# A change to a kernel

A Trainium2 kernel in raw Bass. Each change is traced through the code before it is run; then its result is given, and at the end why.

## The inputs

From the reference program:

~~~python
D_MODEL = 1024
BATCH = 1
SEQ = 256
DEPTH = 2
ATTN_HEADS = 8
HEAD_DIM = 64
ATTN_WIDTH = ATTN_HEADS * HEAD_DIM
CONV_GROUPS = 8
CONV_WIDTH = D_MODEL - ATTN_WIDTH
CONV_KERNEL = 31
MIX_IN = 3 * ATTN_WIDTH + 2 * CONV_WIDTH
ROPE_THETA = 10000.0
MOBA_BLOCK = 256
MOBA_TOPK = 3
MOBA_Q_CHUNK = 32
PEER_HEADS = 8
PEER_NKEYS = 128
PEER_EXPERTS = PEER_NKEYS * PEER_NKEYS
PEER_QDIM = 256
PEER_HALF = PEER_QDIM // 2
PEER_TOPK = 16
PEER_TOK_CHUNK = 128
DEEPNORM_ALPHA = (2 * DEPTH) ** 0.25
DEEPNORM_BETA = (8 * DEPTH) ** -0.25
LN_EPS = 1e-5
kernel_name = "hymba_moba_conformer_peer_deepnorm"
_drawn_inputs = setup_inputs
def setup_inputs(seed: int = 0) -> dict:
    key = jax.random.key(seed)
    ks = jax.random.split(key, 16)
    f32 = jnp.float32
    x = jax.random.normal(ks[0], (BATCH, SEQ, D_MODEL), f32)
    col_scale = jnp.concatenate([
        jnp.ones((2 * ATTN_WIDTH,), f32),
        jnp.full((ATTN_WIDTH,), DEEPNORM_BETA, f32),
        jnp.ones((2 * CONV_WIDTH,), f32)])
    w_in = jax.random.normal(ks[1], (DEPTH, D_MODEL, MIX_IN), f32) * D_MODEL ** -0.5 * col_scale
    conv_w = jax.random.normal(ks[2], (DEPTH, CONV_KERNEL, CONV_WIDTH), f32) * CONV_KERNEL ** -0.5
    conv_b = 0.01 * jax.random.normal(ks[3], (DEPTH, CONV_WIDTH), f32)
    conv_ln_g = 1.0 + 0.01 * jax.random.normal(ks[4], (DEPTH, CONV_WIDTH), f32)
    conv_ln_b = 0.01 * jax.random.normal(ks[5], (DEPTH, CONV_WIDTH), f32)
    w_out = jax.random.normal(ks[6], (DEPTH, D_MODEL, D_MODEL), f32) * D_MODEL ** -0.5 * DEEPNORM_BETA
    ln1_g = 1.0 + 0.01 * jax.random.normal(ks[7], (DEPTH, D_MODEL), f32)
    ln1_b = 0.01 * jax.random.normal(ks[8], (DEPTH, D_MODEL), f32)
    peer_wq = jax.random.normal(ks[9], (DEPTH, D_MODEL, PEER_HEADS * PEER_QDIM), f32) * D_MODEL ** -0.5
    peer_keys = jax.random.normal(ks[10], (DEPTH, PEER_HEADS, 2, PEER_NKEYS, PEER_HALF), f32) * PEER_HALF ** -0.5
    peer_u = jax.random.normal(ks[11], (DEPTH, PEER_EXPERTS, D_MODEL), f32) * D_MODEL ** -0.5
    peer_v = jax.random.normal(ks[12], (DEPTH, PEER_EXPERTS, D_MODEL), f32) * DEEPNORM_BETA
    ln2_g = 1.0 + 0.01 * jax.random.normal(ks[13], (DEPTH, D_MODEL), f32)
    ln2_b = 0.01 * jax.random.normal(ks[14], (DEPTH, D_MODEL), f32)
    return {"x": x, "w_in": w_in, "conv_w": conv_w, "conv_b": conv_b,
            "conv_ln_g": conv_ln_g, "conv_ln_b": conv_ln_b, "w_out": w_out,
            "ln1_g": ln1_g, "ln1_b": ln1_b, "peer_wq": peer_wq, "peer_keys": peer_keys,
            "peer_u": peer_u, "peer_v": peer_v, "ln2_g": ln2_g, "ln2_b": ln2_b}
def setup_inputs(seed=0):
    import zlib
    import numpy as np
    out = dict(_drawn_inputs(seed))
    spreads = {}
    factors = {'conv_b': 2.841, 'conv_ln_g': 3.419, 'conv_ln_b': 3.476}
    for name, (base, spread) in spreads.items():
        noise = np.random.default_rng([zlib.crc32(name.encode()), seed]).standard_normal(out[name].shape)
        drawn = base * np.exp(spread * noise) if base else spread * noise
        out[name] = __import__('jax').numpy.asarray(drawn.astype(out[name].dtype))
    for name, factor in factors.items():
        out[name] = (out[name] * factor).astype(out[name].dtype)
    return out
~~~

## The kernel

This version passes the check below. Parts that the changes do not touch are left out, as marked.

~~~python
from contextlib import ExitStack
import numpy as np
import concourse.bass as bass
from concourse import mybir
P = 128
SEQ, D, DEPTH = 256, 1024, 2
HEADS, DH = 8, 64
AW = HEADS * DH
CW = D - AW
TAPS = 31
PH, NK, TOPK = 8, 128, 16
HC = 2 * PH
# ... lines 13 to 29 left out
RING = 4
# ... lines 31 to 40 left out
WHI_LEAD, WLO_LEAD = 2, 1
# ... lines 42 to 45 left out
TABLE_BLOCKS = 6
# ... lines 47 to 59 left out
TURNS = NK // RING
# ... lines 61 to 74 left out
MATCH_SUMS = 4
V_TILES = NK // 2
V_GROUPS = V_TILES // RING
V_TURN = TURNS - V_GROUPS
V_RAW_GROUPS, V_SLOTS = 3, 4
V_RAW = V_RAW_GROUPS * RING
V_AHEAD = 2
# ... lines 82 to 86 left out
WIDE_SUMS = WIDE * TOPK
SUMS = WIDE_SUMS + (TOPK - WIDE) * NARROW
assert (WIDE + 1) * (NARROW + 1) > TOPK
# ... lines 90 to 94 left out
        self.one = (self.sem, unit)
# ... lines 96 to 115 left out
def build(nc, x_in, stream, keys_t, conv_p, ln_p, rope, causal, x1_dram, out):
# ... lines 117 to 120 left out
    ds = bass.ds
    ctx = ExitStack()
    with ctx:
# ... lines 124 to 168 left out
        ws = place("w_split", [P, RING, 2, SEQ], f32r, at=xt_at)
# ... lines 170 to 178 left out
        gate_slots = ((tables_1, gate_tables("_2u", act + (NK - TABLE_BLOCKS) * SEQ * 4)),
# ... lines 180 to 219 left out
        top_iu = inside("top_index_u", t0 + 2048, [P, TT, HC, TOPK], u32)
        sg_rest = inside("topk_rest", t0 + 4096, [P, TT, TOP_GROUPS, NK])
        top_v = inside("top_values", t0 + 9216, [P, TT, HC, TOPK])
        top_i = inside("top_index", t0 + 11264, [P, TT, HC, TOPK])
        best_v = inside("best_values", t0 + 13312, [P, TT, PH, TOPK])
        best_c = inside("best_places", t0 + 14336, [P, TT, PH, TOPK], u32)
        gate = inside("gates", t0 + 15360, [P, TT, PH, TOPK])
        comb = inside("pair_sums", t0, [P, PAIR_HEADS * TT, SUMS])
        comb_rest = inside("pair_sums_rest", t0 + 4096, [P, PAIR_HEADS * TT, SUMS])
        matched = inside("matched_keys", 77824, [P, TOPK, TT * PH, 2, TOPK], f16)
        key_sums = inside("key_sums", 77824 + MATCH_SUMS * 1024, [P, MATCH_SUMS, 2, TT, PH * TOPK],
                          f16)
        def late(name, n, dt=f32):
            return inside(name, s_at + 1024 * n, [P, TT, PH, TOPK], dt)
# ... lines 234 to 236 left out
        places = inside("row_and_column", s_at, [P, TT * PH, 2, TOPK])
# ... lines 238 to 258 left out
        raw_in = [signal(f"raw_in{j}", (TILES - HALF_TILES - V_TILES) // RING, 16)
# ... lines 260 to 327 left out
        whi_done, wlo_done = signal("w_hi_done", NK), signal("w_lo_done", NK)
# ... lines 329 to 341 left out
        def v_place(m):
            n = V0 + V_TILES + m
# ... lines 344 to 364 left out
        def _(sp):
            def load(turn, rows, j):
                sp.wait_ge(*lo_done[j](0, turn))
                sp.dma_start(raw[:, j, :], stream[ds((RING * rows + j) * P, P), :])\
# ... lines 369 to 376 left out
            for layer in range(DEPTH):
# ... lines 378 to 380 left out
                sp.dma_start(conv_sb[:, :, :], conv_p[ds(layer * P, P), :]).then_inc(*conv_in.one)
                for s in range(SHIFTS):
                    column = (CT - SHIFTED) * PER_CHUNK + s
                    sp.dma_start(four_taps[s * STRIP:(s + 1) * STRIP, :, :],
                                 conv_p[ds(layer * P, P),
# ... lines 386 to 389 left out
                with sp.Fori(first + 1, first + attn) as turn:
                    for j in range(RING):
                        load(turn, turn, j)
                def load_half(f):
                    sp.dma_start(raw_of(f), stream[ds((layer * TILES + WQ0 + f) * P, P), :])\
# ... lines 395 to 414 left out
                def load_v(m):
                    n = V0 + V_TILES + m
                    if m < V_RAW:
                        sp.wait_ge(*wlo_done(layer, 8 + RING * (m + 1)))
                    else:
                        sp.wait_ge(*lo_done[n % RING](layer, (n - V_RAW) // RING + 1))
                    sp.dma_start(v_raw_of(m), stream[ds((layer * TILES + n) * P, P), :])\
                      .then_inc(*v_in[m // 2 % (V_RAW // 2)].one)
                slow = V_TILES - 2 * V_RAW
                with sp.Fori(first + V0 // RING, first + (V0 + slow) // RING) as turn:
                    for j in range(RING):
                        load(turn, turn, j)
                for m in range(slow, V_TILES):
# ... lines 428 to 431 left out
                for m in range(V_RAW, V_TILES):
                    load_v(m)
                if layer + 1 < DEPTH:
                    for j in range(RING):
                        before = V0 + V_TILES - RING + j
                        sp.wait_ge(*lo_done[j](layer, before // RING + 1))
                        sp.dma_start(raw[:, j, :], stream[ds(((layer + 1) * TILES + j) * P, P), :])\
# ... lines 439 to 447 left out
        def _(pool):
# ... lines 449 to 456 left out
            nc.gpsimd.affine_select(out=ident[:, :], in_=ident[:, :], compare_op=ALU.not_equal,
                                    fill=1.0, base=0, pattern=[[-1, P]], channel_multiplier=1)\
              .then_inc(*consts_made.one)
            def diagonal(s):
                return ident[:, s * STRIP:(s + 1) * STRIP]
            pool.wait_ge(*consts_made(0, 1))
            nc.gpsimd.tensor_tensor(strip_sum[:, :], diagonal(0), diagonal(1), ALU.add)\
              .then_inc(*strips_summed.one)
            pool.wait_ge(*strips_summed(0, 1))
            nc.gpsimd.tensor_tensor(strip_part[:, :], strip_sum[:, :], diagonal(2), ALU.add)\
              .then_inc(*strips_summed.one)
            pool.wait_ge(*strips_summed(0, 2))
            nc.gpsimd.tensor_tensor(strip_sum[:, :], strip_part[:, :], diagonal(3), ALU.add)\
              .then_inc(*strips_summed.one)
            for layer in range(DEPTH):
                def unit_to_half(q):
                    slot = slice(q % UNIT_SLOTS, q % UNIT_SLOTS + 1)
                    pool.wait_ge(*bound_made(layer, q + 1))
                    nc.gpsimd.tensor_scalar(whole_number(to_half[:, slot]),
                                            whole_number(bound[:, slot]), -1.0, float(191 << 23),
                                            ALU.mult, ALU.add).then_inc(*unit_made.one)
                unit_to_half(0)
                pool.wait_ge(*peaks_found(layer, 2))
                nc.gpsimd.tensor_scalar(w_unit[:, 0:1], x_peak[:, 0:1], x_peak[:, 1:2], LEAST,
                                        ALU.add, ALU.max).then_inc(*w_made.one)
                nc.gpsimd.tensor_scalar(x_peak[:, 2:3], x_peak[:, 0:1], LN_REACH, x_peak[:, 1:2],
                                        ALU.mult, ALU.add).then_inc(*x_unit.one)
                pool.wait_ge(*x_unit(layer, 1))
                nc.gpsimd.tensor_scalar(x_peak[:, 3:4], x_peak[:, 2:3], LEAST, None, ALU.max)\
                  .then_inc(*x_unit.one)
                pool.wait_ge(*x_power(layer, 1))
                nc.gpsimd.tensor_scalar(whole_number(x_peak[:, 5:6]), whole_number(x_peak[:, 4:5]),
                                        -1.0, float(268 << 23), ALU.mult, ALU.add)\
                  .then_inc(*x_unit.one)
                nc.gpsimd.tensor_scalar(x_peak[:, 6:7], x_peak[:, 4:5], 2.0 ** -15, None,
                                        ALU.mult).then_inc(*x_unit.one)
                pool.wait_ge(*x_unit(layer, 4))
                nc.gpsimd.tensor_scalar(x_peak[:, 7:8], whole_number(x_peak[:, 6:7]),
                                        float(-63 << 23), None, ALU.add).then_inc(*x_unit.one)
                pool.wait_ge(*x_unit(layer, 5))
                for q in range(UNITS):
                    if q:
                        unit_to_half(q)
                    slot = slice(q % UNIT_SLOTS, q % UNIT_SLOTS + 1)
                    nc.gpsimd.tensor_scalar(whole_number(from_half[:, slot]),
                                            whole_number(bound[:, slot]), x_peak[:, 7:8], None,
                                            ALU.add).then_inc(*back_made.one)
                pool.wait_ge(*reach_made(layer, 1))
                nc.gpsimd.tensor_scalar(w_unit[:, 3:4], whole_number(w_unit[:, 1:2]), -1.0,
                                        float(309 << 23), ALU.mult, ALU.add).then_inc(*w_made.one)
                pool.wait_ge(*u_top(layer, 1))
                pool.wait_ge(*w_made(layer, 2))
                nc.gpsimd.tensor_scalar(w_unit[:, 4:5], whole_number(w_unit[:, 2:3]), -1.0,
                                        w_unit[:, 3:4], ALU.mult, ALU.add).then_inc(*w_made.one)
                pool.wait_ge(*w_made(layer, 3))
                nc.gpsimd.tensor_scalar(whole_number(w_unit[:, 5:6]), w_unit[:, 4:5],
                                        float(250 << 23), float(1 << 23), ALU.min, ALU.max)\
                  .then_inc(*w_made.one)
                pool.wait_ge(*w_made(layer, 4))
                nc.gpsimd.tensor_scalar(w_unit[:, 6:7], w_unit[:, 5:6], 1.0 / GATE_UNIT, None,
                                        ALU.mult).then_inc(*w_made.one)
# ... lines 518 to 529 stand in the diff
                        w_half[:, b % RING, 0, :], ALU.subtract).then_inc(*wlo_done.one)
                def v_scale(g):
                    if g == 0:
                        pool.wait_ge(*w_made(layer, 6))
                    pool.wait_ge(*v_bound_made(layer, g + 1))
                    nc.gpsimd.tensor_scalar(whole_number(v_to_half[:, v_slot(g)]),
                                            whole_number(v_bound[:, v_slot(g)]), -1.0,
                                            float(191 << 23), ALU.mult, ALU.add)\
                      .then_inc(*v_made.one)
# ... lines 539 to 552 stand in the diff
                            v_scale(g)
        @block.scalar
        def _(act):
            act.wait_ge(*consts_made(0, 1))
            for _ in range(RING):
                act.sem_inc(gelu_done.sem, 1)
            for layer in range(DEPTH):
                def head(turn, j, following=False):
                    turn, j = turn + j // RING, j % RING
                    after = 0
                    if following:
                        after = (HALF_TILES + V_TILES) // RING
                    elif turn >= WQ0 // RING:
                        after = HALF_TILES // RING
                    act.wait_ge(*raw_in[j](layer, turn - after + 1))
                    act.wait_ge(*tile_used(layer, RING * turn + (j - RING + 1)))
                    nc.scalar.activation(hi[:, j, :], raw[:, j, :], ACT.Copy).then_inc(*hi_done.one)
                def slot_of(f):
                    return slice(f // 2 % UNIT_SLOTS, f // 2 % UNIT_SLOTS + 1)
                def half_head(f):
                    n = WQ0 + f
                    act.wait_ge(*unit_made(layer, f // 2 + 1))
                    act.wait_ge(*tile_used(layer, n - RING + 1 if f else WO0))
                    nc.scalar.activation(half_parts(n)[:, 0, :], raw_of(f), ACT.Copy,
                                         scale=to_half[:, slot_of(f)]).then_inc(*hi_done.one)
                def square(q):
                    if q:
                        act.wait_ge(*squared(layer, q))
                    act.wait_ge(*unit_loaded(layer, q))
                    nc.scalar.activation(unread[:, :, :], raw_unit(q), ACT.Square,
                                         accum_out=squares[:, q % 2:q % 2 + 1])\
                      .then_inc(*squared.one)
                def next_head(f):
                    if f < HALF_TILES:
                        half_head(f)
                    else:
                        head(0, WQ0 + f)
                def x_head(layer, done, t, c):
                    act.wait_ge(*xt_ps(layer, done + 2 * t + c + 1))
                    src = ring_banks[2 * t + c][:, :].rearrange("p (k t) -> p k t", k=4)
                    here = slice(4 * c, 4 * c + 4), 0, slice(t * P, (t + 1) * P)
                    if done:
                        act.wait_ge(*x_unit(layer, 4))
                        nc.scalar.activation(xt_half[:, here[0], here[1], here[2]], src, ACT.Copy,
                                             scale=x_peak[:, 5:6]).then_inc(*xt_hi.one)
                    else:
                        nc.scalar.activation(xt[:, here[0], here[1], here[2]], src, ACT.Copy)\
                          .then_inc(*xt_hi.one)
                def root(which, t):
                    act.wait_ge(*ln_meaned(layer, TT * which + t + 1))
                    nc.scalar.activation(ln_spare[:, :], res[:, t, :], ACT.Square,
                                         bias=ln_mean[:, t:t + 1],
                                         accum_out=ln_squares[:, t:t + 1])\
                      .then_inc(*ln_squared.one)
                    act.wait_ge(*ln_squared(layer, TT * which + t + 1))
                    nc.scalar.activation(ln_std[:, t:t + 1], ln_squares[:, t:t + 1], ACT.Sqrt,
                                         scale=1.0 / D, bias=eps[:, :]).then_inc(*ln_root.one)
                if layer == 0:
                    act.wait_ge(*eps_made(0, 1))
                if layer == 0:
                    head(0, AG0)
# ... lines 614 to 676 left out
                act.dma_start(ln1_g[:, :], ln_p[ds(layer * 4, 1), :].to_broadcast([P, D]))\
                   .then_inc(*ln1_in.one)
                act.dma_start(ln1_b[:, :], ln_p[ds(layer * 4 + 1, 1), :].to_broadcast([P, D]))\
# ... lines 680 to 755 left out
                act.dma_start(keys_sb[:, :, :], keys_t[ds(layer * P, P), :]).then_inc(*keys_in.one)
# ... lines 757 to 849 left out
                def w_head(i, j):
                    i, j = i + j // RING, j % RING
                    act.wait_ge(*tile_used(layer, RING * i + (V0 + j - RING + 1)))
                    nc.scalar.activation(ws[:, j, 0, :], h[:, ds(i * (RING * SEQ) + j * SEQ, SEQ)],
                                         ACT.Copy).then_inc(*whi_done.one)
                def first_w_heads():
                    act.wait_ge(*w_done(layer, GROUPS))
                    act.wait_ge(*squared(layer, UNITS))
                    for b in range(WHI_LEAD):
                        nc.scalar.activation(ws[:, b, 0, :], h[:, b * SEQ:(b + 1) * SEQ],
                                             ACT.Copy).then_inc(*whi_done.one)
# ... lines 861 to 871 left out
                def half_w_head(b):
                    act.wait_ge(*tile_used(layer, V0 + b - RING + 1))
                    nc.scalar.activation(w_half[:, b % RING, 0, :], h[:, b * SEQ:(b + 1) * SEQ],
                                         ACT.Copy).then_inc(*whi_done.one)
# ... lines 876 to 888 left out
                def v_window(i, j):
# ... lines 890 to 894 left out
                    if b + HI_LEAD < V_TILES:
                        head(0, V0 + b + HI_LEAD)
                    elif b + HI_LEAD < NK:
                        half_v_head(b + HI_LEAD - V_TILES)
                    if b + WHI_LEAD == V_TILES:
                        act.wait_ge(*w_done(layer, 2 * GROUPS))
                    if b + WHI_LEAD < V_TILES:
# ... lines 902 to 904 left out
                    g = i - (V_TURN - V_AHEAD)
                    if j < 2 and g < V_GROUPS:
                        v_square(g, j)
                with act.Fori(0, V_TURN - V_AHEAD) as i:
                    v_turn(i)
                for i in range(V_TURN - V_AHEAD, V_TURN):
# ... lines 911 to 915 left out
                act.wait_ge(*wlo_done(layer, SEG))
                act.wait_ge(*g_ps(layer, 2 * GROUPS))
                act.dma_start(ln2_g[:, :], ln_p[ds(layer * 4 + 2, 1), :].to_broadcast([P, D]))\
                   .then_inc(*ln2_in.one)
                act.dma_start(ln2_b[:, :], ln_p[ds(layer * 4 + 3, 1), :].to_broadcast([P, D]))\
                   .then_inc(*ln2_in.one)
                for i in range(V_TURN, TURNS):
# ... lines 923 to 932 left out
        def _(dve):
# ... lines 934 to 946 left out
            for layer in range(DEPTH):
                step = Steps(dve, dve_steps, layer * DVE_STEPS, DVE_STEPS)
                def rest(turn, j):
                    turn, j = turn + j // RING, j % RING
                    dve.wait_ge(*hi_done(layer, RING * turn + (j + 1)))
                    vec.tensor_tensor(lo[:, j, :], raw[:, j, :], hi[:, j, :].bitcast(f32),
                                      ALU.subtract).then_inc(*lo_done[j].one)
# ... lines 954 to 960 left out
                def half_rest(f):
# ... lines 962 to 964 left out
                    vec.scalar_tensor_tensor(here[:, 1, :], raw_of(f), to_half[:, slot:slot + 1],
                                             here[:, 0, :], ALU.mult, ALU.subtract)\
# ... lines 967 to 973 left out
                def half_v_rest(m):
                    n, g, slot = v_place(m)
                    dve.wait_ge(*hi_done(layer, n + 1))
                    vec.scalar_tensor_tensor(half_w[:, slot, 1, :], v_raw_of(m),
                                             v_to_half[:, v_slot(g)], half_w[:, slot, 0, :],
                                             ALU.mult, ALU.subtract).then_inc(*lo_done[slot].one)
# ... lines 980 to 988 left out
                def v_sums_out(g, t):
                    done = 2 * TT * (g + 1)
                    if t == 0:
                        dve.wait_ge(*tile_used(layer, V0 + V_TILES + RING * (g + 1)))
                        if g < 0:
                            dve.wait_ge(*wlo_done(layer, SEG))
# ... lines 995 to 1000 left out
                    for c in range(2):
# ... lines 1002 to 1004 left out
                        else:
                            vec.scalar_tensor_tensor(here, src, v_back[:, v_slot(g)], here,
                                                     ALU.mult, ALU.add).then_inc(*v_out.one)
                def add_x(t, before):
                    dve.wait_ge(*x1_back(layer, TT))
                    dve.wait_ge(*v_out(layer, before))
                    vec.scalar_tensor_tensor(v_sum[:, t, :], x[:, t, :], ALPHA, v_sum[:, t, :],
                                             ALU.mult, ALU.add).then_inc(*x_added.one)
# ... lines 1013 to 1017 left out
                def x_rests(done):
                    for t, c in ((0, 0), (0, 1), (1, 0), (1, 1)):
                        dve.wait_ge(*xt_hi(layer, done + 2 * t + c + 1))
                        src = ring_banks[2 * t + c][:, :].rearrange("p (k t) -> p k t", k=4)
                        if done:
                            here = xt_half[:, 4 * c:4 * c + 4, :, t * P:(t + 1) * P]
                            vec.scalar_tensor_tensor(here[:, :, 1, :], src, x_peak[:, 5:6],
                                                     here[:, :, 0, :], ALU.mult, ALU.subtract)\
                               .then_inc(*xt_lo.one)
                        else:
                            here = xt[:, 4 * c:4 * c + 4, :, t * P:(t + 1) * P]
                            vec.tensor_tensor(here[:, :, 1, :], src, here[:, :, 0, :].bitcast(f32),
                                              ALU.subtract).then_inc(*xt_lo.one)
                def layer_norm(which, gain, shift, last):
                    halves = [slice(c * HALF, (c + 1) * HALF) for c in range(2)]
                    def summed(t, c):
                        cols, sums = halves[c], acc_banks[2 * t + c][:, :]
                        if which:
                            step(vec.scalar_tensor_tensor(
                                res[:, t, cols], sums, v_back[:, v_slot(V_GROUPS - 1)],
                                v_sum[:, t, cols], ALU.mult, ALU.add,
                                accum_out=ln_sum[:, 2 * t + c:2 * t + c + 1]))
                        else:
                            step(vec.scalar_tensor_tensor(
                                res[:, t, cols], x[:, t, cols], ALPHA, sums, ALU.mult, ALU.add,
                                accum_out=ln_sum[:, 2 * t + c:2 * t + c + 1]))
                    def centred_gain(t):
                        step.settle()
                        vec.tensor_scalar(ln_mean[:, t:t + 1], ln_sum[:, 2 * t:2 * t + 1],
                                          ln_sum[:, 2 * t + 1:2 * t + 2], -1.0 / D,
                                          ALU.add, ALU.mult).then_inc(*ln_meaned.one)
                        dve.wait_ge(*ln_meaned(layer, TT * which + t + 1))
                        for cols in halves:
                            step(vec.scalar_tensor_tensor(
                                x[:, t, cols], res[:, t, cols], ln_mean[:, t:t + 1],
                                gain[:, cols], ALU.add, ALU.mult))
                    def scaled_shift(t):
# ... lines 1055 to 1057 left out
                        for cols in halves:
                            vec.scalar_tensor_tensor(
                                x[:, t, cols], x[:, t, cols], ln_rstd[:, t:t + 1],
                                shift[:, cols], ALU.mult, ALU.add).then_inc(*last.one)
# ... lines 1062 to 1086 left out
                def taps(count, chunks):
                    for _ in range(count):
# ... lines 1089 to 1093 left out
                        if n == (0, PE_SHARE)[c]:
                            tap_step[c] = step(vec.tensor_scalar(
                                acc[:, c, :], window, weight, conv_sb[:, c, TAPS:TAPS + 1],
                                ALU.mult, ALU.add))
                        else:
                            step.settle(tap_step[c])
                            tap_step[c] = step(vec.scalar_tensor_tensor(
                                acc[:, c, :], window, weight, acc[:, c, :], ALU.mult, ALU.add))
                        tap[c], tapped[0] = n + 1, c
                def rotate(banks, dst, before, tokens=range(TT)):
                    for t in tokens:
# ... lines 1105 to 1119 left out
                        vec.tensor_tensor(dst[:, t, :], m1[:, :], m2[:, :], ALU.add)\
# ... lines 1121 to 1163 left out
                step(vec.tensor_tensor(acc[:, 1, :], conv_banks[1][:, 0:SEQ], acc[:, 1, :],
                                       ALU.add))
# ... lines 1166 to 1185 left out
                def pv_rests(pair):
                    dve.wait_ge(*mix_hi(layer, pair + 1))
                    vec.tensor_tensor(mixed[:, pair, 1, :], pv_bank[:, 0:SEQ],
                                      mixed[:, pair, 0, :].bitcast(f32), ALU.subtract)\
                       .then_inc(*mix_lo.one)
                def conv_rest(c):
                    dve.wait_ge(*mix_conv_hi(layer, c + 1))
                    vec.tensor_tensor(mixed[:, PAIRS + c, 1, :], sq[:, c, :],
                                      mixed[:, PAIRS + c, 0, :].bitcast(f32), ALU.subtract)\
# ... lines 1195 to 1199 left out
                vec.scalar_tensor_tensor(
                    xc[:, :, :], total_bank[:, None, 0:SEQ].to_broadcast([P, CT, SEQ]),
                    -float(TOTALS), acc[:, :, :], ALU.mult, ALU.add).then_inc(*centred.one)
# ... lines 1203 to 1205 left out
                vec.tensor_scalar(rstd[:, 1, :], total_bank[:, SEQ:2 * SEQ], float(TOTALS), EPS,
                                  ALU.mult, ALU.add)\
# ... lines 1208 to 1294 left out
                for i in range(PH // PAIR_HEADS):
                    for e in range(PAIR_HEADS):
                        g0 = 2 * (PAIR_HEADS * i + e)
                        sums = comb[:, TT * e:TT * e + TT, :]
                        for cols, a0, n_a, n_b in ((slice(0, WIDE_SUMS), 0, WIDE, TOPK),
                                                   (slice(WIDE_SUMS, SUMS), WIDE, TOPK - WIDE,
# ... lines 1301 to 1304 left out
                            step(vec.tensor_tensor(
                                sums[:, :, cols].rearrange("p t (a b) -> p t a b", b=n_b),
                                first[:, :, :, None].to_broadcast(shape),
                                second[:, :, None, :].to_broadcast(shape), ALU.add))
                    more_rests(1)
                    step.settle_alone(dve_held)
                    top16(lambda g: best_v[:, g % TT, PAIR_HEADS * i + g // TT, :],
                          lambda g: best_c[:, g % TT, PAIR_HEADS * i + g // TT, :],
                          comb, comb_rest, B_RESTS[i])
                step.settle()
                vec.tensor_tensor(gate[:, :, :, :].rearrange("p t g k -> p (t g) k"),
                                  best_v[:, :, :, :].rearrange("p t g k -> p (t g) k"),
                                  best_v[:, :, :, 0:1].rearrange("p t g k -> p (t g) k")
                                  .to_broadcast([P, TT * PH, TOPK]),
                                  ALU.subtract).then_inc(*best_done.one)
                def whole(t):
                    return t[:, :, :, :]
                shift, mask = ALU.logical_shift_right, ALU.bitwise_and
                step(vec.tensor_scalar(whole(row_u), whole(best_c), 4, None, shift))
                step(vec.tensor_scalar(whole(col_u), whole(best_c), 15, None, mask))
                step(vec.tensor_scalar(whole(narrow_u), whole(best_c), 2, None, shift))
                step(vec.tensor_copy(whole(place_f), whole(best_c)))
                more_rests(1)
                step.settle()
                step(vec.tensor_copy(whole(row_f), whole(row_u)))
                step(vec.tensor_copy(whole(col_f), whole(col_u)))
                step(vec.tensor_copy(whole(narrow_f), whole(narrow_u)))
                step(vec.tensor_scalar(whole(is_narrow), whole(place_f), float(WIDE_SUMS), None,
                                       ALU.is_ge))
                more_rests(1)
                step.settle()
                step(vec.tensor_scalar(whole(place_f), whole(narrow_f),
                                       float(WIDE - WIDE_SUMS // NARROW), None, ALU.add))
                step(vec.tensor_scalar(whole(narrow_u), whole(best_c), NARROW - 1, None, mask))
                step.settle()
                step(vec.tensor_copy(whole(narrow_f), whole(narrow_u)))
                step(vec.tensor_tensor(whole(place_f), whole(place_f), whole(row_f), ALU.subtract))
                more_rests(1)
                step.settle()
                step(vec.tensor_tensor(whole(narrow_f), whole(narrow_f), whole(col_f),
                                       ALU.subtract))
                step(vec.tensor_tensor(whole(place_f), whole(place_f), whole(is_narrow), ALU.mult))
                step.settle()
                step(vec.tensor_tensor(whole(narrow_f), whole(narrow_f), whole(is_narrow),
                                       ALU.mult))
                def place_of(h):
                    return places[:, :, h, :]
                def by_head(t):
                    return t[:, :, :, :].rearrange("p t e k -> p (t e) k")
                step(vec.tensor_tensor(place_of(0), by_head(row_f), by_head(place_f), ALU.add))
                step.settle()
                step(vec.tensor_tensor(place_of(1), by_head(col_f), by_head(narrow_f), ALU.add))
                step.settle_alone(dve_held)
                keys_of = top_i[:, :, :, :].rearrange("p t g k -> p (t g) k")
                for a in range(TOPK):
                    step(vec.scalar_tensor_tensor(
                        matched[:, a].rearrange("p g h k -> p (g h) k"),
                        places[:, :, :, :].rearrange("p g h k -> p (g h) k"), float(a),
                        keys_of[:, :, a:a + 1].to_broadcast([P, TT * HC, TOPK]),
                        ALU.is_equal, ALU.mult))
                    more_rests(C_RESTS[a])
                def add_matches(into, of):
                    step.settle()
                    step(vec.tensor_tensor(matched[:, into:into + MATCH_SUMS],
                                           matched[:, into:into + MATCH_SUMS],
                                           matched[:, of:of + MATCH_SUMS], ALU.add))
                add_matches(0, MATCH_SUMS)
# ... lines 1372 to 1382 stand in the diff
                                       gate[:, :, :, :].rearrange("p t g k -> p (t g) k"), X,
                                       ALU.add))
                step.settle()
                step(vec.reciprocal(gate_inv[:, :, :], gate_sum[:, :, :]))
                step.settle()
                vec.tensor_tensor(gate[:, :, :, :].rearrange("p t g k -> p (t g) k"),
                                  gate[:, :, :, :].rearrange("p t g k -> p (t g) k"),
                                  gate_inv[:, :, :].rearrange("p t g -> p (t g)")[:, :, None]
                                  .to_broadcast([P, TT * PH, TOPK]), ALU.mult)\
                   .then_inc(*chosen.one)
                chosen_at = U0 + RING * CHOSEN_TURN
                assert made[0] <= chosen_at + LO_LEAD, made[0] - U0
                more_rests(chosen_at + LO_LEAD - made[0])
                dve.wait_ge(*x1_kept(layer, TT))
                for t in range(TT):
                    tok = slice(t * P, (t + 1) * P)
                    dve.wait_ge(*chosen_ps(layer, t + 1))
                    for n in range(3):
                        src = bank[t][:, min(n, 1) * P:(min(n, 1) + 1) * P]
                        step(vec.tensor_copy(i_t[:, tok, n, :],
                                             src[:, :, None].to_broadcast([P, P, 2])))
                    groups = slice(t * P // GROUP, (t + 1) * P // GROUP)
                    gates = bank[t][:, 2 * P:3 * P].rearrange("p (g t) -> p g t", t=GROUP)
                    twice = gates[:, :, :, None].to_broadcast([P, P // GROUP, GROUP, 2])
                    step(vec.tensor_scalar(gate_part[:, groups, 0, :, :], twice, GATE_UNIT, None,
                                           ALU.mult))
                    step.settle()
                    vec.scalar_tensor_tensor(gate_part[:, groups, 1, :, :], twice, GATE_UNIT,
                                             gate_part[:, groups, 0, :, :], ALU.mult,
                                             ALU.subtract).then_inc(*tables.one)
                    more_rests(RING // TT)
                    if t + 1 < TT:
                        dve.wait_ge(*tables(layer, t + 1))
                dve.wait_ge(*tables(layer, TT))
                dve.sem_inc(dve_held, 1)
                def u_rest(i, j):
                    any_rest(U0 + RING * i + j + LO_LEAD)
                pairs = [P, PARTS, GROUP, SEG // 2, 2]
                def one_hots(seg, i, k, slot=0):
                    one_hot = gate_slots[seg][slot][0]
                    tok = ds(i * (TURN_GROUPS * GROUP) + k * GROUP, GROUP)
                    shape = [P, GROUP, 3, SEG // 2, 2]
                    vec.tensor_tensor(
                        one_hot[:, :, :].rearrange("p t (n k e) -> p t n k e", n=3, e=2),
                        key_block[:, 2 * seg:2 * seg + 3].rearrange("p n (k e) -> p n k e", e=2)
                        [:, None, :, :, :].to_broadcast(shape),
                        i_t[:, tok][:, :, :, None, :].to_broadcast(shape),
                        ALU.is_equal).then_inc(*hot_done.one)
                def gated(seg, i, k, slot=0):
                    one_hot, gated_a = gate_slots[seg][slot]
                    dve.wait_ge(*hot_done(layer, seg * GROUPS + TURN_GROUPS * i + (k + 1)))
                    vec.tensor_tensor(
                        gated_a[:, :, :, :].rearrange("p n t (k e) -> p n t k e", e=2),
                        one_hot[:, :, 0:SEG].rearrange("p t (k e) -> p t k e", e=2)
                        [:, None, :, :, :].to_broadcast(pairs),
                        gate_part[:, ds(i * TURN_GROUPS + k, 1)]
                        .rearrange("p g n t e -> p (g n) t e")
                        [:, :, :, None, :].to_broadcast(pairs),
                        ALU.mult).then_inc(*gated_done.one)
                def gate_block(seg, i, k):
                    dve.wait_ge(*g_ps(layer, seg * GROUPS + TURN_GROUPS * i + (k + 1)))
                    here = h_blocks[:, seg * SEG:(seg + 1) * SEG,
                                    ds(i * (TURN_GROUPS * GROUP) + k * GROUP, GROUP)]
                    src = (acc_banks, ring_banks)[seg][k % 2][:, :]
                    scale = w_unit[:, 6:7] if seg else 1.0 / GATE_UNIT
# ... lines 1448 to 1454 stand in the diff
                        half_v_rest(RING * i + tile + LO_LEAD - V_TILES)
                    else:
                        rest(i + V0 // RING, tile + LO_LEAD)
                    if unrolled and tile == 2:
                        v_bound_of(i - (V_TURN - V_AHEAD))
                def turn_by_group(seg, i, following, next_made=False):
                    for k in range(TURN_GROUPS):
                        gate_block(seg, i, k)
                        afters = [(seg, i, k + 1)] if k + 1 < TURN_GROUPS else following
                        for slot, after in enumerate(afters):
                            if not (next_made and k == 0):
                                one_hots(*after, slot)
                        for j in range(GROUP_TILES):
                            rest_beside(seg, i, GROUP_TILES * k + j)
                            if j == 0:
                                for slot, after in enumerate(afters):
                                    gated(*after, slot)
                def turn_by_pair(seg, i, following, unrolled=False):
                    for k in range(TURN_GROUPS):
                        gate_block(seg, i, k)
                        after = following[k]
                        if after:
                            one_hots(*after, k)
                        for j in range(GROUP_TILES):
                            rest_beside(seg, i, GROUP_TILES * k + j, unrolled)
                            if after and j == 0:
                                gated(*after, k)
                for i in range(CHOSEN_TURN + 1, G_TURN):
                    for j in range(RING):
                        u_rest(i, j)
                        if i == G_TURN - 1 and j < 2:
                            one_hots(0, 0, j, j)
                            gated(0, 0, j, j)
                dve.wait_ge(*gelu_done(layer, SEG))
                dve.sem_inc(dve_held, 1)
                for i in range(G_TURN - 2):
# ... lines 1491 to 1496 stand in the diff
                dve.wait_ge(*gelu_done(layer, NK))
                dve.sem_inc(dve_held, 1)
                turn_by_group(1, 0, [(1, 1, 0)], next_made=True)
                dve.wait_ge(*wlo_done(layer, TABLE_BLOCKS))
                turn_by_group(1, 1, [(1, 2, 0), (1, 2, 1)])
                with dve.Fori(2, V_TURN - V_AHEAD) as i:
                    turn_by_pair(1, i, ((1, i + 1, 0), (1, i + 1, 1)))
                i = V_TURN - V_AHEAD
                turn_by_pair(1, i, ((1, i + 1, 0), (1, i + 1, 1)), True)
                turn_by_pair(1, G_TURN - 1, (None, None), True)
                for g in range(V_GROUPS):
                    for j in range(RING):
                        m = RING * g + j + LO_LEAD
                        if m < V_TILES:
                            half_v_rest(m)
                        if j < TT:
                            v_sums_out(g - 1, j)
                        if j == 2 and g + V_AHEAD < V_GROUPS:
                            v_bound_of(g + V_AHEAD)
                        if j == 3 and g in X_ADDED_AT:
                            add_x(X_ADDED_AT.index(g), 2 * TT * (g + 1))
                dve.wait_ge(*x_added(layer, TT))
                dve.wait_ge(*v_out(layer, 2 * TT * V_GROUPS))
                dve.wait_ge(*v_back_made(layer, V_GROUPS))
                dve.wait_ge(*ln2_in(layer, 2))
                layer_norm(1, ln2_g, ln2_b, x_ready)
                assert step.n == DVE_STEPS, step.n
        @block.tensor
        def _(pe):
            mm = nc.tensor.matmul
            for _ in range(RING):
                pe.sem_inc(tile_used.sem, 1)
            pe.wait_ge(*consts_made(0, 1))
            pe.wait_ge(*masks_made(0, 3))
            pe.wait_ge(*sums_made(0, 1))
            for layer in range(DEPTH):
                def keep_clock(count):
                    for n in range(count):
                        c, k = n % 2, n // 2 % 4
                        mm(ring_banks[2 + c][:, k * P:(k + 1) * P], ident_b[:, :], tri[:, :],
                           start=True, stop=True)
                def transpose_x(ready, t, c):
                    pe.wait_ge(*ready)
                    for k in range(4):
                        cols = slice((4 * c + k) * P, (4 * c + k + 1) * P)
                        last = nc.tensor.transpose(ring_banks[2 * t + c][:, k * P:(k + 1) * P],
                                                   x[:, t, cols], ident[:, :])
                    last.then_inc(*xt_ps.one)
                def weight(part, slot, k):
                    return (hi, lo)[part][:, slot, k * P:(k + 1) * P]
                def half_weight(part, slot, k):
                    return half_w[:, slot, part, k * P:(k + 1) * P]
                def first_half_weight(part, slot, k):
                    tile = half_parts(WQ0 if slot == WQ0 % RING else WQ0 + 1)
                    return tile[:, part, k * P:(k + 1) * P]
                def unit_sum(first, turn=0):
                    pe.wait_ge(*squared(layer, 2 * turn + (first + 1)))
                    if first > 2:
                        pe.wait_ge(*bound_made(layer, 2 * turn + first))
                    upper = squares[:, first % 2:first % 2 + 1].bitcast(bf16)[:, 1:2]
                    mm(unit_bank(first), sums_of[:, :], upper, start=True, stop=True)\
                      .then_inc(*summed_ps.one)
                def tile_by_x(slot, dst, weight=weight, xt=xt, between=None):
                    for k in range(KC):
                        if between and k == SUM_BEHIND:
                            between()
                        mm(dst, weight(0, slot, k), xt[:, k, 0, :], start=k == 0, stop=False)
# ... lines 1564 to 1841 left out
                def gate_matrices(seg, i, k, slot=0):
                    one_hot, gated_a = gate_slots[seg][slot]
                    pe.wait_ge(*gated_done(layer, seg * GROUPS + TURN_GROUPS * i + (k + 1)))
                    pe.wait_ge(*w_done(layer, seg * GROUPS + TURN_GROUPS * i + (k - 1)))
                    for t in range(GROUP):
                        dst = (acc_banks, ring_banks)[seg][k % 2][:, t * SEG:(t + 1) * SEG]
# ... lines 1848 to 1856 left out
                with pe.Fori(1, CHOSEN_TURN) as i:
# ... lines 1858 to 1860 left out
                for t in range(TT):
                    for c in range(2):
                        for a in range(MATCH_SUMS):
                            mm(bank[t][:, c * P:(c + 1) * P], key_sums[:, a, c, t, :],
                               ident_h[:, :], start=a == 0, stop=a == MATCH_SUMS - 1)
# ... lines 1866 to 1868 left out
                with pe.Fori(CHOSEN_TURN, G_TURN) as i:
# ... lines 1870 to 1877 left out
                with pe.Fori(0, TURNS - G_TURN - 2) as i:
# ... lines 1879 to 1884 left out
                def v_part(j):
                    return lambda part, t, k: ws[:, j, part, t * P:(t + 1) * P]
# ... lines 1887 to 1896 left out
                def v_ready(i, j):
                    pe.wait_ge(*lo_done[j](layer, i + (V0 // RING + 1)))
                    pe.wait_ge(*wlo_done(layer, RING * i + (j + 1)))
# ... lines 1900 to 1909 left out
                def half_v_turn(g):
                    for j in range(RING):
                        v_ready(V_TURN + g, j)
# ... lines 1913 to 1916 left out
                        if j == 2 and g + V_AHEAD < V_GROUPS:
                            v_sum_of(g + V_AHEAD)
# ... lines 1919 to 1921 left out
                with pe.Fori(2, V_TURN - V_AHEAD) as i:
                    v_turn(i, gates=2)
                v_turn(V_TURN - 2, gates=2, sums=0)
                v_turn(V_TURN - 1, gates=2, final=True, sums=1)
# ... lines 1926 to 1973 left out
~~~

## The check

Each version is built for the chip and then run in the instruction-level simulator with its race detector on. The run must end, and the outputs must be finite and agree with the reference within bounds. A version can fail by a data race, a semaphore race, a deadlock, NaN or inf, wrong values, a read of memory that it has not written, or a refusal by the build. The simulator fills memory that was never written with NaN and refuses most reads of bytes that still belong to an earlier tile.

## Change 1, to the kernel above

~~~diff
--- before.py
+++ after.py
@@ -518,12 +518,9 @@
                 nc.gpsimd.tensor_scalar(w_unit[:, 7:8], whole_number(w_unit[:, 5:6]), -1.0,
                                         float(190 << 23), ALU.mult, ALU.add)\
                   .then_inc(*w_made.one)
-                def w_rest(i, j):
-                    pool.wait_ge(*whi_done(layer, RING * i + (j + 1)))
-                    nc.gpsimd.tensor_tensor(
-                        ws[:, j, 1, :], h[:, ds(i * (RING * SEQ) + j * SEQ, SEQ)],
-                        ws[:, j, 0, :].bitcast(f32), ALU.subtract).then_inc(*wlo_done.one)
                 def half_w_rest(b):
+                    if b == V_TILES:
+                        pool.wait_ge(*wlo_done(layer, V_TILES))
                     pool.wait_ge(*whi_done(layer, b + 1))
                     nc.gpsimd.tensor_tensor(
                         w_half[:, b % RING, 1, :], h[:, b * SEQ:(b + 1) * SEQ],
@@ -539,14 +536,9 @@
                     nc.gpsimd.tensor_scalar(whole_number(v_back[:, v_slot(g)]),
                                             whole_number(v_bound[:, v_slot(g)]), w_unit[:, 7:8],
                                             None, ALU.add).then_inc(*v_back_made.one)
-                with pool.Fori(0, V_TURN - V_AHEAD) as i:
-                    for j in range(RING):
-                        w_rest(i, j)
                 for i in range(V_TURN - V_AHEAD, TURNS):
                     for j in range(RING):
-                        if i < V_TURN:
-                            w_rest(i, j)
-                        else:
+                        if i >= V_TURN:
                             half_w_rest(RING * i + j)
                         g = i - (V_TURN - V_AHEAD) - 1
                         if j == 0 and 0 <= g < V_GROUPS:
@@ -1372,11 +1364,11 @@
                 add_matches(2 * MATCH_SUMS, 3 * MATCH_SUMS)
                 more_rests(1)
                 step.settle()
-                for h in range(2):
+                for side in range(2):
                     step(vec.tensor_tensor(
-                        key_sums[:, :, h].rearrange("p a t (e k) -> p a (t e) k", k=TOPK),
-                        matched[:, 0:MATCH_SUMS, :, h, :],
-                        matched[:, 2 * MATCH_SUMS:3 * MATCH_SUMS, :, h, :], ALU.add))
+                        key_sums[:, :, side].rearrange("p a t (e k) -> p a (t e) k", k=TOPK),
+                        matched[:, 0:MATCH_SUMS, :, side, :],
+                        matched[:, 2 * MATCH_SUMS:3 * MATCH_SUMS, :, side, :], ALU.add))
                 more_rests(1)
                 dve.wait_ge(*gate_exp(layer, 1))
                 step(vec.tensor_reduce(gate_sum[:, :, :].rearrange("p t g -> p (t g)"),
@@ -1448,7 +1440,15 @@
                     vec.scalar_tensor_tensor(here, src.rearrange("p (t b) -> p b t", b=SEG),
                                              scale, here, ALU.mult, ALU.mult)\
                        .then_inc(*w_done.one)
+                def w_rest(i, j):
+                    i, j = i + j // RING, j % RING
+                    dve.wait_ge(*whi_done(layer, RING * i + (j + 1)))
+                    vec.tensor_tensor(
+                        ws[:, j, 1, :], h[:, ds(i * (RING * SEQ) + j * SEQ, SEQ)],
+                        ws[:, j, 0, :].bitcast(f32), ALU.subtract).then_inc(*wlo_done.one)
                 def rest_beside(seg, i, tile, unrolled=False):
+                    if seg and not (unrolled and RING * i + tile + WLO_LEAD >= V_TILES):
+                        w_rest(i, tile + WLO_LEAD)
                     if seg == 0:
                         u_rest(i + G_TURN, tile)
                     elif unrolled and RING * i + tile + LO_LEAD >= V_TILES:
@@ -1491,6 +1491,7 @@
                     turn_by_pair(0, i, ((0, i + 1, 0), (0, i + 1, 1)))
                 turn_by_pair(0, G_TURN - 2, ((0, G_TURN - 1, 0), None))
                 turn_by_group(0, G_TURN - 1, [(1, 0, 0)])
+                w_rest(0, 0)
                 dve.wait_ge(*w_made(layer, 6))
                 dve.wait_ge(*g_ps(layer, GROUPS + 1))
                 one_hots(1, 0, 1)
~~~

### Trace

1. The diff, in order.
 - Pool hunk 1 removes Pool's `w_rest` (reads `h` and `ws[:, j, 0, :]`, writes `ws[:, j, 1, :]`, increments `wlo_done`). `half_w_rest` gains a wait for `wlo_done(layer, V_TILES)` at b == `V_TILES`.
 - Pool hunk 2 removes the `Fori` that called `w_rest`, and the branch below `V_TURN`.
 - DVE hunk 1 renames a loop variable from `h` to `side` in the `key_sums` additions.
 - DVE hunk 2 adds a DVE `w_rest`, called by `rest_beside` for seg 1 at `tile + WLO_LEAD`.
 - DVE hunk 3 adds `w_rest(0, 0)` after `turn_by_group(0, G_TURN - 1, ...)`.

2. Constants. `RING` = 4, `NK` = 128, `TURNS` = 32, `V_TILES` = 64, `V_GROUPS` = 16, `V_TURN` = 16, `V_AHEAD` = 2, `WLO_LEAD` = 1, `WHI_LEAD` = 2, `TABLE_BLOCKS` = 6. The value of `G_TURN` is left out. The seg 1 calls run turns 0, 1, then 2 to 13, then 14, then `G_TURN - 1`, and `PE` ends its own loop at `V_TURN - 1`, so 16 fits.

3. Pool's removed waits. The old block held `pool.wait_ge(*whi_done(...))`, and the new one holds the same on `dve`. `half_w_rest(64)` still waits for `whi_done(layer, 65)`. The remaining Pool loop starts at i = 14 and calls `v_scale` and its companions at the same places. Its first `half_w_rest` has b = 64, and that is where the new wait stands, so Pool increments `wlo_done` 65 to 128 only after DVE has made 64. Is there a semaphore race from two incrementers? Within a layer the guard orders DVE's 64 before Pool's 64. For the next layer, DVE reaches `w_rest` only after `layer_norm(1, ...)`, which needs the last sums, and those depend on the last half tiles; `v_ready` waits on `wlo_done`. The increments are therefore chained.

4. The rename. Inside the DVE function `for h in range(2)` would make `h` a local name, and the new `w_rest` needs the outer tensor `h`. With `side` in its place the tensor is seen. `place_of(h)` is a parameter of its own function. Whether another assignment of `h` exists in the left-out DVE lines cannot be told from what is printed.

5. Operand legality. `vec.tensor_tensor` takes `h[...]` and `ws[:, j, 0, :].bitcast(f32)` and writes `ws[:, j, 1, :]`, all in SBUF and all over 128 partitions, so both inputs start in quadrant 0. This is the form of `rest`, `lo = raw - hi.bitcast(f32)`, already on the same engine. In the index `ds(i * (RING * SEQ) + j * SEQ, SEQ)`, the new line `i, j = i + j // RING, j % RING` turns tile 3 + 1 = 4 into turn i + 1, slot 0, as `w_head` does.

6. Coverage of DVE's `w_rest`. One call comes before, with b = 0. Turn i, tile t makes b = 4i + t + 1. Turn 0 makes 1 to 4, turn 1 makes 5 to 8, turn 14 makes 57 to 60, and turn 15 makes 61 to 63 with b = 64 skipped by `unrolled and ... >= V_TILES`. The total is 64, each b once.

7. Can `w_rest(0, 0)` itself hang? It waits for `whi_done(layer, 1)`. Act's `first_w_heads` waits for `w_done(layer, GROUPS)` and `squared(layer, UNITS)`. The last seg 0 `gate_block` is in the turn that precedes the call, so `w_done` reaches `GROUPS`. What Act does before `first_w_heads` is left out, but it includes gelu work at most up to `NK`. DVE already waits for `gelu_done(layer, NK)` a little later, before `gated(1, 0, 1)`. Between the new call and that wait stand only two waits and `one_hots(1, 0, 1)`, whose `hot_done` is read by DVE's own `gated` in the printed lines. Nothing printed makes Act depend on these, so this call shows no cycle.

8. The slot of `ws`. `w_head` waits for `tile_used` four tiles back before it rewrites `ws[:, j, 0, :]`. PE's `v_ready` waits for `wlo_done(layer, RING * i + (j + 1))` before the tile is used. `tile_used` thus covers both PE's and DVE's use of the old tile, and overwriting slot part 1 is ordered behind PE through `whi_done`.

9. Other DVE waits on `wlo_done`. Two are printed: `wlo_done(layer, SEG)` in `v_sums_out` at g < 0, and `dve.wait_ge(*wlo_done(layer, TABLE_BLOCKS))` between `turn_by_group(1, 0, ...)` and `turn_by_group(1, 1, ...)`. The first comes after all 64 DVE calls; since `V_TILES` is `NK // 2` and two segments cover `NK`, `SEG` is 64 and it is met. The second used to wait on Pool, which ran independently. Who supplies its six increments now?

10. Count at that wait. `w_rest(0, 0)` gives 1. `turn_by_group(1, 0, ...)` runs `rest_beside` with tiles `GROUP_TILES * k + j`. These must be 0 to 3, because the same index drives `rest(i + V0 // RING, tile + LO_LEAD)` once per tile of a four-tile turn. Each adds one: b = 1, 2, 3, 4. The count is 5 of 6. The sixth, b = 5, is `w_rest(1, 1)` in the first `rest_beside` of `turn_by_group(1, 1, ...)`, which stands behind the wait in DVE's own stream.

11. Could another engine add the sixth? Pool is the only other incrementer printed, and its first increment is behind `pool.wait_ge(*wlo_done(layer, V_TILES))`, needing 64. Is there a start offset on this semaphore? `v_ready` asks for b + 1 for tile b, and the per-layer total `NK` = 128 equals 64 + 64, so no spare increment exists. In layer 0 the semaphore stands at 5 and DVE asks for 6.

12. Effect on the rest. PE can use V tiles whose `wlo_done` is at most 5, then stops at tile 5. Act runs a little ahead and stops on `tile_used`. Pool holds at 64. DVE never moves. The cycle is DVE's wait on its own later instruction and does not depend on timing.

13. Weighing. Slots, operand forms, the name `h` and the two-engine use of `wlo_done` hold on the printed lines. The first fault expected is the certain one: DVE waiting for `wlo_done(layer, 6)` after making only five, in layer 0. No earlier race or bad read was found. The forecast is a deadlock.

Verdict before the run: it deadlocks (chance of passing: 3 in 100).

### Result

The version deadlocked.

~~~text
DeadlockException: Deadlock detected!
simulate(): machine quiescent with 32 timeline(s) still parked — deadlock:
  core 0 I-12375: parked on SemWait { wait: SyncWait { sync_type: semaphore, id: 219, ant_name: Some("w_lo_done"), wait_mode: sem_ge_imm, wait_value: Some(6), wait_reg: None }, receive_overhead_ns: 29 }
  core 0 I-1593: parked on SemWait { wait: SyncWait { sync_type: semaphore, id: 112, ant_name: Some("v_bound_made"), wait_mode: sem_ge_imm, wait_value: Some(1), wait_reg: None }, receive_overhead_ns: 35 }
  core 0 I-17384: parked on SemWait { wait: SyncWait { sync_type: semaphore, id: 139, ant_name: Some("lo_done2"), wait_mod
~~~

## Trying a fix

Steps 9 to 11 found it: `w_lo_done` parked at value 6 is DVE's own `TABLE_BLOCKS` wait, with five made. The wait belongs directly before slot 1's `one_hots`; by then `w_rest(1, 1)` and `w_rest(1, 2)` have been issued. The message is cut at `lo_done2`.

~~~diff
--- before.py
+++ after.py
@@ -1464,4 +1464,6 @@
                         for slot, after in enumerate(afters):
                             if not (next_made and k == 0):
+                                if slot:
+                                    dve.wait_ge(*wlo_done(layer, TABLE_BLOCKS))
                                 one_hots(*after, slot)
                         for j in range(GROUP_TILES):
@@ -1499,5 +1501,4 @@
                 dve.sem_inc(dve_held, 1)
                 turn_by_group(1, 0, [(1, 1, 0)], next_made=True)
-                dve.wait_ge(*wlo_done(layer, TABLE_BLOCKS))
                 turn_by_group(1, 1, [(1, 2, 0), (1, 2, 1)])
                 with dve.Fori(2, V_TURN - V_AHEAD) as i:
~~~

Only turn 1's last group uses slot 1 in `turn_by_group`. With likely two tiles per group, seven increments stand before that wait for 6, so DVE can pass while the table blocks, likely the first six of `h`, stay guarded. The seventh increment follows the counted six on DVE. The remaining risk is a later cycle among Act, PE and DVE in left-out lines, or a race the deadlock hid; a pass is more likely. Chance of passing: 83 in 100.

The patched version passed the check.

The run confirms that DVE gets past the moved wait and that the check finds no second fault; the patched version was not run on a chip. This cures the deadlock and keeps `w_rest` on DVE. The message does not name the engine, and PE's `v_ready(1, 1)` asks for the same six; the count in DVE's own stream and the passing patch single out DVE's wait. The try states the order of `w_rest(1, 1)` and `w_rest(1, 2)` as fact, but it rests on left-out `GROUP_TILES` and `TURN_GROUPS`. What the wait guards stays a guess, and no run removed it alone.

## Why change 1 failed

The rule: an engine that waits for a count must have the increments that fill it either ahead of the wait in its own stream or from another engine or a DMA that can make them without that wait ending first. It follows from the code and from the Trainium skill's PSUM page, which calls VectorE's queue strict FIFO. Before the change, Pool ran all 64 `w_rest` calls on its own queue. A chip would hang too (not run).

The trace in hindsight. Steps 9 to 11 decided it, and they hold.

Step 12 is false in "Pool holds at 64". At i = 15, j = 0, g = 15 - 14 - 1 = 0, so `v_scale(0)`, guarded by `0 <= g < V_GROUPS`, waits for `v_bound_made(layer, 1)`; `half_w_rest(64)` comes only at i = 16. The message's `v_bound_made` at 1 agrees. The verdict does not depend on this.

PE's stop "at tile 5" in step 12 rests on lines left out. `G_TURN` = 16 in step 2 is inferred. Whether another `h` is assigned in DVE's left-out lines, which step 4 leaves open, is settled by the patched version as far as the simulator shows.

To carry over. When increments move from one engine to another, list every wait on that semaphore in the receiving engine's own stream and count the increments issued before each; a wait once fed by an independent queue may now need an instruction behind itself.
